# A change to a kernel

A Trainium2 kernel in Tile. Each change is traced through the code before it is run; then its result is given, and at the end why.

## The inputs

From the reference program:

~~~python
D_MODEL = 1024
BATCH = 1
SEQ = 512
DEPTH = 2
N_MIXERS = 2
CHUNK = 64
A_HEADS = 8
A_DK = 128
A_DV = 128
A_CONV = 5
A_W = A_HEADS * A_DK
A_VW = A_HEADS * A_DV
A_CONV_CH = 2 * A_W + A_VW
A_IN = 2 * A_W + 2 * A_VW + 4 * A_HEADS
B_HEADS = 4
B_DK = 128
B_DV = 256
B_RANK = 16
B_TAU = 16.0
B_KW = B_HEADS * B_DK
B_VW = B_HEADS * B_DV
B_IN = 2 * B_KW + 2 * B_VW + 2 * B_RANK
D_FF = 4 * D_MODEL
DEEPNORM_ALPHA = (2 * DEPTH) ** 0.25
DEEPNORM_BETA = (8 * DEPTH) ** -0.25
LN_EPS = 1e-5
RMS_EPS = 1e-6
N_A_LAYERS = (DEPTH + 1) // 2
N_B_LAYERS = DEPTH // 2
kernel_name = "hybrid_gdn_gla_deepnorm_encoder"
F32 = jnp.float32
_drawn_inputs = setup_inputs
def setup_inputs(seed: int = 0) -> dict:
    key = jax.random.key(seed)
    ks = jax.random.split(key, 20)
    nrm = jax.random.normal
    x = nrm(ks[0], (BATCH, SEQ, D_MODEL), F32)
    a_w_in = nrm(ks[1], (N_A_LAYERS, D_MODEL, A_IN), F32) * D_MODEL ** -0.5
    a_conv = nrm(ks[2], (N_A_LAYERS, A_CONV, A_CONV_CH), F32) * A_CONV ** -0.5
    a_alog = jnp.log(jax.random.uniform(ks[3], (N_A_LAYERS, 2, A_HEADS), F32, 1.0, 16.0))
    dt = jnp.exp(jax.random.uniform(ks[4], (N_A_LAYERS, 2, A_HEADS), F32, math.log(1e-3), math.log(1e-1)))
    a_dt_bias = dt + jnp.log(-jnp.expm1(-dt))
    a_norm_g = 1.0 + 0.02 * nrm(ks[5], (N_A_LAYERS, A_DV), F32)
    a_w_out = nrm(ks[6], (N_A_LAYERS, A_VW, D_MODEL), F32) * (A_VW ** -0.5 * DEEPNORM_BETA)
    b_w_in = nrm(ks[7], (N_B_LAYERS, D_MODEL, B_IN), F32) * D_MODEL ** -0.5
    b_gate_w2 = nrm(ks[8], (N_B_LAYERS, 2, B_RANK, B_KW), F32) * B_RANK ** -0.5
    b_gate_b = 0.1 * nrm(ks[9], (N_B_LAYERS, 2, B_KW), F32)
    b_norm_g = 1.0 + 0.02 * nrm(ks[10], (N_B_LAYERS, B_DV), F32)
    b_w_out = nrm(ks[11], (N_B_LAYERS, B_VW, D_MODEL), F32) * (B_VW ** -0.5 * DEEPNORM_BETA)
    ln1_g = 1.0 + 0.02 * nrm(ks[12], (DEPTH, D_MODEL), F32)
    ln1_b = 0.02 * nrm(ks[13], (DEPTH, D_MODEL), F32)
    mlp_w1 = nrm(ks[14], (DEPTH, D_MODEL, D_FF), F32) * D_MODEL ** -0.5
    mlp_w2 = nrm(ks[15], (DEPTH, D_FF, D_MODEL), F32) * (D_FF ** -0.5 * DEEPNORM_BETA)
    ln2_g = 1.0 + 0.02 * nrm(ks[16], (DEPTH, D_MODEL), F32)
    ln2_b = 0.02 * nrm(ks[17], (DEPTH, D_MODEL), F32)
    return {"x": x, "a_w_in": a_w_in, "a_conv": a_conv, "a_alog": a_alog, "a_dt_bias": a_dt_bias,
            "a_norm_g": a_norm_g, "a_w_out": a_w_out, "b_w_in": b_w_in, "b_gate_w2": b_gate_w2,
            "b_gate_b": b_gate_b, "b_norm_g": b_norm_g, "b_w_out": b_w_out, "ln1_g": ln1_g,
            "ln1_b": ln1_b, "mlp_w1": mlp_w1, "mlp_w2": mlp_w2, "ln2_g": ln2_g, "ln2_b": ln2_b}
def setup_inputs(seed=0):
    import zlib
    import numpy as np
    out = dict(_drawn_inputs(seed))
    spreads = {}
    factors = {'a_norm_g': 8.0, 'b_gate_b': 6.308, 'b_norm_g': 8.0}
    for name, (base, spread) in spreads.items():
        noise = np.random.default_rng([zlib.crc32(name.encode()), seed]).standard_normal(out[name].shape)
        drawn = base * np.exp(spread * noise) if base else spread * noise
        out[name] = __import__('jax').numpy.asarray(drawn.astype(out[name].dtype))
    for name, factor in factors.items():
        out[name] = (out[name] * factor).astype(out[name].dtype)
    return out
~~~

## The kernel

This version passes the check below. Parts that the changes do not touch are left out, as marked.

~~~python
import contextlib
import math
import numpy as np
import concourse.bass as bass
from concourse import mybir
from concourse.masks import make_identity
F32 = mybir.dt.float32
F32R = mybir.dt.float32r
BF16 = mybir.dt.bfloat16
F16 = mybir.dt.float16
AF = mybir.ActivationFunctionType
ALU = mybir.AluOpType
AX = mybir.AxisListType
PSUM = bass.MemoryType.PSUM
P = 128
S = 512
D = 1024
KT = D // P
NT = S // P
# ... lines 20 to 23 left out
class Ctx:
    def __init__(self, tc, nc, pools):
        self.tc, self.nc = tc, nc
        self.const, self.big, self.wst, self.whl, self.small = pools
# ... lines 28 to 30 left out
        self.xth = self.xtl = self.xt = None
# ... lines 32 to 34 left out
    def dma(self, out, in_):
        self.dma_i += 1
        eng = self.nc.sync
        eng.dma_start(out, in_)
    def exp_ln_after(self, ins):
        with self.tc.issue_after(ins.ins):
            self.nc.scalar.preload_act_table_set("natural_log_exp_and_others")
# ... lines 42 to 49 left out
        last = traced[-1]
# ... lines 51 to 63 left out
            self.psum = {tag: es.enter_context(self.tc.tile_pool(name="ps" + tag, bufs=n, space=PSUM))
                         for tag, n in bufs.items()}
            yield
    def bank(self, shape, dt, name, tag):
        return self.psum[tag].tile(list(shape), dt, name=name, tag=tag)
    def split(self, src, shape, pool=None):
        nc = self.nc
        if pool is None:
            hi = self.whl.tile(shape, F32R, name="wh", tag="wh")
            lo = self.whl.tile(shape, F32R, name="wl", tag="wl")
        else:
            if len(pool) == 2:
                both = pool[0].tile([P, 4, 512], F32R, name="wb", tag=pool[1], bufs=3)
                hi, lo = both[:, 0:2, :], both[:, 2:4, :]
                nc.scalar.copy(hi, src)
                self.low = nc.vector.tensor_tensor(lo, src, hi.bitcast(F32), ALU.subtract)
                return hi, lo
            pool, hi, lo, bufs = pool
            hi = pool.tile(shape, F32R, name=hi, tag=hi, bufs=bufs)
            lo = pool.tile(shape, F32R, name=lo, tag=lo, bufs=bufs)
        nc.scalar.copy(hi, src)
        self.low = nc.vector.tensor_tensor(lo, src, hi.bitcast(F32), ALU.subtract)
        return hi, lo
    def split_by_dma(self, src, shape):
        nc = self.nc
        hi = self.whl.tile(shape, F32R, name="wh", tag="wh")
        lo = self.whl.tile(shape, F32R, name="wl", tag="wl")
        nc.scalar.copy(hi, src)
        nc.scalar.mul(lo, hi.bitcast(F32), -1.0)
        nc.gpsimd.dma_start(lo, src, accum_op=ALU.add)
        return hi, lo
    def wcols(self, w, c0, n=P, pool=None, by_dma=False):
        st = self.wst.tile([P, KT, n], F32, name="wst", tag="wst")
        self.dma(st, w[:, c0:c0 + n].rearrange("(k p) n -> p k n", p=P))
        return self.split_by_dma(st, [P, KT, n]) if by_dma else self.split(st, [P, KT, n], pool)
    def wrows(self, w, r0, c0, pool=None):
        st = self.wst.tile([P, 2, 512], F32, name="wst", tag="wst")
        self.dma(st, w[r0:r0 + 2 * P, c0:c0 + 512].rearrange("(k p) n -> p k n", p=P))
        return self.split(st, [P, 2, 512], pool)
    def mm3(self, ps, ah, al, bh, bl, start, stop, stick=False, **kw):
        mm = self.nc.tensor.matmul
        mm(ps, ah, bh, start=start, stop=False, **kw)
        with self.tc.high_priority() if stick else contextlib.nullcontext():
            mm(ps, ah, bl, start=False, stop=False, **kw)
            mm(ps, al, bh, start=False, stop=stop, **kw)
# ... lines 109 to 112 left out
        hi = both[:, :, :n * times]
# ... lines 114 to 123 left out
    def proj_cm(self, w, c0, tag, n=P, name="pj", parts=None):
        wh, wl = parts or self.wcols(w, c0, n)
        ps = self.bank([P, S], F32, name=name, tag=tag)
# ... lines 127 to 146 left out
        self.xth = self.big.tile([P, KT, S], F32R, name="xth", tag="xth")
        self.xtl = self.big.tile([P, KT, S], F32R, name="xtl", tag="xtl")
    def xpose(self, t, src, tags=("tp",), qs=(0, 1), warm=None):
# ... lines 150 to 170 left out
        src = self.xt[t]
# ... lines 172 to 178 left out
        st = self.small.tile([P, 2, 6], F32, name="bst", tag="bst1", bufs=3)
# ... lines 180 to 210 left out
    def load_ln(self, g, b, tile, after=None):
# ... lines 212 to 220 left out
    def layernorm(self, z, out, par, last=False, split=1):
        nc = self.nc
        w = 512 // split
        st = self.small.tile([P, 2 * split, 6], F32, name="bst", tag=f"bst{split}", bufs=(4, 3, 2)[split])
# ... lines 225 to 267 left out
    def out_last(self, w, ks, lhs, z, tags, par, homes=None, xtags=("tp",), late=0, room=None):
# ... lines 269 to 273 left out
        def part(t, hf, js):
# ... lines 275 to 279 left out
            for i in js:
                ah, al = lhs(ks[i], sl)
                wh, wl = ws[hf][i // 2]
# ... lines 283 to 303 left out
def mlp(c, w1, w2, g, b, left, before=None, out=None):
    tc, nc = c.tc, c.nc
    V, A, T = nc.vector, nc.scalar, nc.tensor
    G = 4
    GF = FF // G // P
    HF = GF // 2
    HT = S // 2
    with c.banks(pj=2, X=2, Y=2, Z=2), tc.tile_pool(name="mlp", bufs=2) as pool:
# ... lines 312 to 323 left out
        def raw():
            return pool.tile([P, 2, 512], F32, name="w2r", tag="w2r", bufs=8)
        def load(gi, i, j, after=None):
            for q in range(2):
                load_part(gi, i, j, q, after)
        def load_part(gi, i, j, q, after=None):
            blocks[i, j, q] = t = raw()
            r = (gi * GF + i * HF + 2 * q) * P
            ins = nc.sync.dma_start(t, w2[r:r + 2 * P, 512 * j:512 * j + 512].rearrange("(k p) n -> p k n", p=P))
# ... lines 333 to 342 left out
        def combos():
            f = lambda t: t.bitcast(F32)
            tmp = pool.tile([P, 2, HF, HT], F32, name="tx", tag="h", bufs=3)
            u, v = tmp[:, 0], tmp[:, 1]
            a12, a21, a22 = x_block(0, 1), x_block(1, 0), x_block(1, 1)
            op = {1: x_block(0, 0), 2: a12, 4: a22}
            def pair_of(i, src, dst):
                A.copy(dst[0], src)
                V.tensor_tensor(dst[1], src, f(dst[0]), ALU.subtract)
                op[i] = dst
            def diff(out, a, b):
                V.tensor_tensor(out, f(a[0]), f(b[0]), ALU.subtract)
                V.tensor_tensor(out, out, f(a[1]), ALU.add)
                V.tensor_tensor(out, out, f(b[1]), ALU.subtract)
            def neg(out, a, b):
                V.scalar_tensor_tensor(out, a, -1.0, f(b[0]), ALU.mult, ALU.subtract)
                V.tensor_tensor(out, out, f(b[1]), ALU.subtract)
            diff(v, a22, a21)
            yield op
            pair_of(5, v, t_pair(0))
            yield op
            diff(u, op[1], a21)
            yield op
            neg(v, u, a22)
            yield op
            pair_of(6, v, t_pair(1))
            yield op
            if before:
                for t in range(NT):
                    c.affine(t, lnp)
                    yield op
            neg(v, v, a12)
            yield op
            pair_of(3, v, t_pair(2))
            yield op
            while not_done:
                yield op
            pair_of(7, u, a21)
        def urgent():
            return tc.high_priority()
        def pairs(op, hs):
# ... lines 384 to 388 left out
                    raws[n, i] = t = c.wst.tile([P, KT, P], F32, name="wst", tag="wst")
# ... lines 390 to 392 left out
            def half(n, i, k):
                return raws[n, i][:, K * k:K * k + K, :]
            def halves(i, j, t):
                ws[i], ws[j] = [[x[:, K * k:K * k + K, :] for x in t] for k in range(2)]
            def first(n):
# ... lines 398 to 410 left out
            def bank():
                return c.bank([P, S], F32, name="pq", tag="pj")[:, :HT]
# ... lines 413 to 461 left out
        def pair(src, where="ah"):
            return c.split(src, [P, HF, HT], pool=ring(where))
        def add(t, hf, ps, op=ALU.add, cs=slice(0, 512)):
# ... lines 465 to 491 left out
        def seconds(hs, tail):
            seq = [(gi, i) for gi in range(G - 1) for i in (1, 2, 5, 6, 7, 3, 4)]
            left = {}
            def operand(gi, i):
                a11, a12, a21, a22 = quarters(hs[gi])
# ... lines 497 to 517 left out
            for m, (gi, i) in enumerate(seq):
# ... lines 519 to 525 left out
                for u in range(4):
                    q, j = divmod(u, 2)
                    wh, wl = parts[gi, i][q]
                    ah, al = left[gi, i]
                    sl = slice(j * P, (j + 1) * P)
# ... lines 531 to 552 left out
        def last(gi, hs):
            a, ws = {}, {}
            def home(tag, shape):
                if tag == "wst":
                    return c.wst.tile(shape, F32R, name=tag, tag=tag)
# ... lines 558 to 560 left out
            def two(x, shape, hi, lo):
                hi, lo = home(hi, shape), home(lo, shape)
# ... lines 563 to 591 left out
            def part(ps, t, hf, ks, cs=slice(0, 512)):
                sl = slice(t % 2 * P, t % 2 * P + P)
                for k in ks:
                    wh, wl = ws[4 * hf + k // 2]
# ... lines 596 to 599 left out
            for t in range(NT):
                pss = [c.bank([P, 512], F32, name="pl", tag="YZX"[(2 * t + hf) % 3]) for hf in range(2)]
                end = out is not None and t == NT - 1
                for k0 in (0, HF) if t == 0 else (0,):
                    for hf in range(2):
# ... lines 605 to 612 left out
                        else:
                            part(pss[hf], t, hf, range(HF))
                            if hf and out is None:
# ... lines 616 to 619 left out
                c.layernorm(c.xh(t), c.xh(t), par, last=out is not None or t == NT - 1, split=1 + end)
                if end:
                    for hf, q in enumerate((nc.sync, nc.scalar)):
                        q.dma_start(out[t * P:(t + 1) * P, 512 * hf:512 * hf + 512], c.xh(t)[hf])
                elif out is not None:
# ... lines 625 to 628 left out
        if before:
            rows = iter(pool.tile([P, 4, 4, P], F32, name="yt", tag="h", bufs=3)[:, i] for i in range(4))
            c.cols = (c.cols[0], lambda: next(rows))
        between = {}
        for j, t in enumerate(left):
            for q, run in enumerate(c.xposes(t, "Y", "Z")):
                between[(2, 4 * q) if j == len(left) - 1 else (0, 4 + 3 * q)] = run
        with c.in_order(mybir.EngineType.PE), c.in_order(mybir.EngineType.Pool):
            hs = {0: h}
            tail = last(G - 1, hs)
            units = seconds(hs, tail)
            halves = c.proj_halves(specs, between)
            for f, ps in enumerate(halves):
# ... lines 642 to 646 left out
            combo = combos()
            def run(n):
                for _ in range(n):
                    next(combo, None)
            op = next(combo)
# ... lines 652 to 654 left out
            for f in range(4, GF):
                nw = c.wcols(w1, (f + 1) * P) if f + 1 < GF else None
                run(1 if f == 6 else 2)
                done = feature(f, h, w)
                w = nw
                if f in (4, 5):
                    load_part(0, 1, 1, f % 2, done)
                if f == 5:
                    load(0, 1, 0, acts[-1])
                if f == 6:
                    next(units)
                    next(work)
            not_done.clear()
            for _ in combo:
                pass
            with c.in_order(mybir.EngineType.Activation):
                for _ in work:
                    next(units)
                next(units, None)
            par.extend(c.load_ln(g, b, ln_tile(), acts[-1]))
            for _ in tail:
                pass
def load_x(c, x, tags, zero):
    c.new_xt()
    c.new_x()
    for t in range(NT):
        c.dma(c.xt[t], x[t * P:(t + 1) * P, :])
    idle = c.bank([P, S], F32, name="idle", tag="pj")
    def warm(n=1):
        for _ in range(n):
# ... lines 685 to 689 left out
def sel_masks(c, pool, tmp, mark):
# ... lines 691 to 693 left out
    for w in (1, 2, 4, 8, 16, 32, 64, 128):
        f = tmp().rearrange("p (a b) -> p a b", b=w)
        first = nc.gpsimd.memset(f, 1.0)
        if w == 1:
            c.after(first, mark)
# ... lines 699 to 714 left out
B_H, B_DV = 4, 256
class GlaConst:
    def __init__(self, c, pool, gate_b, norm_g, cols, ln):
        self.pool = pool
        self.load = lambda: (c.ln_cols(cols, *ln), self.fetch(c, pool, gate_b, norm_g))
    def fetch(self, c, pool, gate_b, norm_g):
        nc = c.nc
        self.gb = pool.tile([P, 2, B_H], F32, name="gb", bufs=1)
        ins = nc.gpsimd.dma_start(self.gb, gate_b.rearrange("n (h p) -> p n h", p=P), allow_slow_non_contiguous=True)
        c.after(ins, c.low)
        self.ngb = pool.tile([P, 2, B_H], F32, name="ngb", bufs=1)
        nc.gpsimd.tensor_scalar(self.ngb, self.gb, -1.0, None, ALU.mult)
        self.gcol = pool.tile([P, B_DV // P], F32, name="gcol", bufs=1)
        ins = nc.gpsimd.dma_start(self.gcol, norm_g.rearrange("(i p) -> p i", p=P), allow_slow_non_contiguous=True)
        c.after(ins, c.low)
def gla(c, gc, w_in, gate_w2, w_out, cols):
    tc, nc = c.tc, c.nc
    H = B_H
    with c.banks(ac=2, tp=2, X=2, Y=2), tc.tile_pool(name="gla", bufs=2) as pool, \
            tc.tile_pool(name="keep", bufs=1, space=bass.MemoryType.DRAM) as keep:
        o_tiles = {}
        def o_pair(hs):
            if hs not in o_tiles:
                names = (("oth", "otl"), ("c7", "c3"))[hs]
                o_tiles[hs] = [pool.tile([P, KT // 2, S], F32R, name=("oth", "otl")[i], tag=names[i], bufs=1) for i in range(2)]
            return o_tiles[hs]
        gst = c.wst.tile([P, KT, 32], F32, name="gst", tag="wst")
        base = 2 * H * P + 2 * H * B_DV
        c.dma(gst, w_in[:, base:base + 32].rearrange("(k p) n -> p k n", p=P))
        specs = [(c.stack(gst, 3), "gps", "ac")]
        specs += [(c.wcols(w_in, c0), nm, "XY"[nm == "pjk"]) for c0, nm in ((0, "pjq"), (H * P, "pjk"))]
        with c.in_order(mybir.EngineType.PE):
            gps, *qk0 = c.proj_halves(specs, dict(zip(((2, 0), (2, 4)), c.xposes(NT - 1, "tp", "tp"))))
        low = slice(64, 96)
        gl3 = pool.tile([P, S], F32R, name="gl3", tag="gl3", bufs=1)
        nc.scalar.copy(gl3, gps)
        nc.vector.tensor_tensor(gl3[low, :], gps[low, :], gl3[low, :].bitcast(F32), ALU.subtract)
        w2f = c.wst.tile([P, 2, S], F32, name="w2f", tag="wst")
        nc.gpsimd.memset(w2f, 0.0)
        for d in range(2):
            for i in range(4):
                r = 32 * i + 16 * d
                c.dma(w2f[r:r + 16, d, :], gate_w2[d])
        low = slice(32, 64)
        w23 = pool.tile([P, 2, S], F32R, name="w23", tag="w23", bufs=1)
        nc.scalar.copy(w23, w2f)
        nc.vector.tensor_tensor(w23[low], w2f[low], w23[low].bitcast(F32), ALU.subtract)
        g = (gl3, w23, gc.gb, gc.ngb, gc.gcol)
        heads = [GlaHead(c, pool, h, w_in, g, gc.masks, o_pair) for h in range(H)]
        z = []
        kept = keep.tile([S, D], F32, name="kept")
        for t in range(NT):
            c.dma(kept[t * P:(t + 1) * P, :], c.xt[t])
        lhs = lambda k, sl: tuple(t[:, k % 4, sl] for t in o_pair(k // 4))
        early = list(range(KT // 2))
        vr = GlaValues(c, pool, w_in, heads)
        with c.in_order(mybir.EngineType.PE):
            list(heads[0].qk(qk0))
# ... lines 773 to 780 stand in the diff
                c.new_xt()
                for t in range(NT):
                    c.dma(c.xt[t], kept[t * P:(t + 1) * P, :])
                    z.append(c.xh(t))
                yield from c.out_pieces(w_out, early, lhs, z, ("X", "Y"))
            work = stream()
# ... lines 787 to 805 stand in the diff
            behind(99)
        c.new_x()
        return c.out_last(w_out, list(range(KT // 2, KT)), lhs, z, ("X", "Y"), cols,
# ... lines 809 to 889 stand in the diff
        def fetch(t, i, j, q, add):
            rows = slice((4 * i + 2 * q) * P, (4 * i + 2 * q + 2) * P)
            v0 = 2 * B_H * P + (h + j) * B_DV
            for n, c0 in enumerate((v0, v0 + B_H * B_DV)):
                dst = t[:, :, n * B_DV:(n + 1) * B_DV]
                src = self.w_in[rows, c0:c0 + B_DV].rearrange("(k p) n -> p k n", p=P)
                if add:
                    G.dma_start(dst, src, accum_op=ALU.add)
# ... lines 898 to 924 stand in the diff
            if i == 1:
                X = [c.bank([P, 2 * B_DV], F32, name="pjv", tag="X") for _ in range(2)]
            elif i in (2, 5):
                Y = [c.bank([P, 2 * B_DV], F32, name="pjv", tag="Y") for _ in range(2)]
            bk = Y if i in (2, 5, 3) else X
            for un in range(4):
                q, j = divmod(un, 2)
                if nx and j == 0:
                    split(nx, q)
                    nn = {2: 6, 5: 7, 6: 4, 7: 3}.get(nx if nx != 2 else None)
                    if i == 1:
                        pass
                    if nx == 5:
                        load(6, q)
                        load(7, q)
                    elif nx == 6:
                        load(4, q)
                    elif nx == 7:
                        load(3, q)
                if j == 1:
                    next(first, None)
                wh, wl = ws[i, q]
                ah, al = self.op[i]
                sl = slice(j * P, (j + 1) * P)
                for k in (2 * q, 2 * q + 1):
                    c.mm3(bk[j], ah[:, k, sl], al[:, k, sl], wh[:, k % 2, :], wl[:, k % 2, :],
                          i in (1, 2, 5) and k == 0, k == 3, skip_group_check=True)
                if q:
                    with c.tc.high_priority():
                        if i == 1:
                            A.copy(vs[0][:, j, :], X[j])
                        elif i == 2:
                            V.tensor_tensor(vs[0][:, j, :], vs[0][:, j, :], Y[j], ALU.add)
                        elif i == 5:
                            A.mul(vs[1][:, 2 + j, :], Y[j], -1.0)
                        elif i == 6:
                            A.mul(vs[1][:, j, :], X[j], -1.0)
                        elif i == 7:
                            V.tensor_tensor(vs[1][:, 2 + j, :], vs[1][:, 2 + j, :], X[j], ALU.subtract)
                        elif i == 4:
                            A.copy(vs[0][:, 2 + j, :], X[j])
                        else:
                            V.tensor_tensor(vs[1][:, j, :], vs[1][:, j, :], Y[j], ALU.subtract)
                if i == order[-1] and un == 3:
                    for x in vs:
                        last = A.activation(x[:, :, B_DV:], x[:, :, B_DV:], AF.Silu)
                    c.exp_ln_after(last)
                yield
class GlaHead:
# ... lines 974 to 979 stand in the diff
        c, h = self.c, self.h
        V, A = c.nc.vector, c.nc.scalar
        gl3, w23, gb, ngb, _ = self.consts
        if d == 0:
            self.F = self.pool.tile([P, 2, S], F32, name="F", tag="F", bufs=2)
        ps = c.bank([P, S], F32, name="lg", tag="tp")
        c.nc.tensor.matmul(ps, w23[:, d, h * P:(h + 1) * P], gl3, start=True, stop=True)
        e = self.t2("ge", 1)
        A.activation(e, ps, AF.Abs, bias=gb[:, d, h:h + 1])
        A.activation(e, e, AF.Exp, scale=-1.0)
        A.activation(e, e, AF.Ln, bias=1.0)
        r = self.t2("gr", 1)
        A.activation(r, ps, AF.Relu, bias=ngb[:, d, h:h + 1], scale=-1.0)
        V.tensor_tensor(r, r, e, ALU.add)
        A.activation(self.F[:, 1 - d, :], r, AF.Exp, scale=-1.0 / 16.0)
    def qk(self, ps=None):
        c, h = self.c, self.h
        A = c.nc.scalar
        self.q, self.k = self.t2("q"), self.t2("k")
        for i, (t, nm) in enumerate(((self.q, "pjq"), (self.k, "pjk"))):
            if ps is None:
                wh, wl = c.wcols(self.w_in, (i * B_H + h) * P, by_dma=False)
                bk = c.bank([P, S], F32, name=nm, tag="XY"[i])
                for k in range(KT):
                    c.mm3(bk, wh[:, k, :], wl[:, k, :], c.xth[:, k, :], c.xtl[:, k, :], k == 0, k == KT - 1)
                    if k % 2:
                        if k == KT - 1:
# ... lines 1007 to 1010 left out
    def keep(self, i, t, ps):
        if i == 0:
            self.c.nc.scalar.mul(t, ps, float(P) ** -0.5)
        else:
            self.c.nc.scalar.copy(t, ps)
    def levels(self):
        c, pool, q, k = self.c, self.pool, self.q, self.k
        V, A, T = c.nc.vector, c.nc.scalar, c.nc.tensor
        t2 = self.t2
        F = self.F
# ... lines 1021 to 1028 left out
        def score(kh, qh):
            ps = c.bank([P, NT, P], F32, name="scp", tag="ac")
            for n in range(NT):
                sl = slice(n * P, (n + 1) * P)
                T.matmul(ps[:, n, :], kh[:, sl], qh[:, sl], start=True, stop=True)
# ... lines 1034 to 1037 left out
        A.mul(k2, k, 2.0)
        s = 1
        while s < P:
            qh = t2("qh")
            V.tensor_tensor(blk(qh, s), blk(q, s), diag(F, s), ALU.mult)
# ... lines 1043 to 1048 left out
            def bc(i, half, idx):
                return blk(F[:, i, :], s)[:, :, half, idx:idx + 1].to_broadcast([P, nb, s])
            for i in range(2):
                e = blk(E[:, i, :], s)[:, :, i, :]
                if s == 1:
                    A.copy(e, bc(1 - i, 1 - i, 0))
                else:
                    V.tensor_tensor(e, e, bc(1 - i, 1 - i, (1 - i) * (s - 1)), ALU.mult)
            a = F[:, 0, :]
            x = bass.AP(a.tensor, a.offset + s, [list(a.ap[0]), [2 * s, nb], [S - 1, 2], [0, s]])
            V.tensor_tensor(diag(F, s), diag(F, s), x, ALU.mult)
            yield s
            ps = score(kh, qh)
            if s == 1:
                A.copy(sc, ps)
                V.copy_predicated(sc, bm(0), score(k2, q))
            elif s < FREE:
                V.copy_predicated(sc, bm(s), ps)
            else:
                for a in range(0, P, s):
# ... lines 1069 to 1075 stand in the diff
        t2 = self.t2
        F, E = self.F, self.E
        kd, qd = [], []
        for d in range(2):
            x = t2(("ge", "gr")[d], 1)
            V.tensor_tensor(x, k, E[:, d, :], ALU.mult)
# ... lines 1082 to 1092 stand in the diff
            o = pool.tile([P, NT, P], F32, name=f"kdt{d}", tag=f"kdt{d}", bufs=1)
            A.copy(o, ps)
            kt.append(o)
        states = [{}, {}]
        cur = [None, None]
# ... lines 1098 to 1104 stand in the diff
                nw = pool.tile([P, B_DV], F32, name=f"st{d}", tag=f"st{d}", bufs=3)
                if cur[d] is None:
# ... lines 1107 to 1120 stand in the diff
            for i, (l, r) in enumerate(mm):
                T.matmul(ops, l, r, start=i == 0, stop=i == len(mm) - 1)
            o = pool.tile([P, B_DV], F32, name="o", tag="o", bufs=4)
            A.copy(o, ops)
            A.activation(ops, o, AF.Square, accum_out=self.ss[:, n:n + 1])
            self.ob[n] = o
    def norm(self):
        c, h = self.c, self.h
        V, A, T = c.nc.vector, c.nc.scalar, c.nc.tensor
        gcol = self.consts[-1]
        rs = c.small.tile([P, NT], F32, name="rs", tag="rs")
        c.rsqrt(rs, self.ss, NT, 1.0 / B_DV, RMS_EPS)
        for n, o in self.ob.items():
            V.scalar_tensor_tensor(o, o, rs[:, n:n + 1], self.vs[:, n, B_DV:], ALU.mult, ALU.mult)
        for i in range(2):
# ... lines 1136 to 1138 left out
            hi, lo = [t[:, 2 * h % 4 + i, :].rearrange("p (n t) -> p n t", n=NT) for t in self.o_pair(h // 2)]
            A.mul(hi, ps, gcol[:, i:i + 1])
            V.scalar_tensor_tensor(lo, ps, gcol[:, i:i + 1], hi.bitcast(F32), ALU.mult, ALU.subtract)
A_H = 8
NEG = -1e30
class GdnConst:
    def __init__(self, c, pool, pz, w_in, a_log, dt_bias, conv_w, norm_g, behind):
        self.c, self.pool = c, pool
        nc = c.nc
        G, V = nc.gpsimd, nc.vector
# ... lines 1149 to 1157 left out
        with c.in_order(mybir.EngineType.Pool):
            self.gates(w_in, a_log, dt_bias, conv_w, norm_g, behind)
            self.masks()
    def tri(self, t, d, strict, keep, drop):
        G = self.c.nc.gpsimd
        first = G.memset(t, keep)
        G.affine_select(out=t, in_=t, compare_op=ALU.is_gt if strict else ALU.is_ge, fill=drop, base=0,
                        pattern=[[1 - 2 * d, P]], channel_multiplier=2 * d - 1)
        return first
    def masks(self):
        c, pool = self.c, self.pool
        G = c.nc.gpsimd
        self.idb = pool.tile([P, P], BF16, name="idb", bufs=1)
        G.tensor_copy(self.idb, c.ident)
        self.idh = pool.tile([P, P], F16, name="idh", bufs=1)
        G.tensor_copy(self.idh, c.ident)
        self.mi = [pool.tile([P, P], BF16, name=f"mi{d}", bufs=1) for d in range(2)]
        for d in range(2):
            t = pool.tile([P, P], F32, name="tri", tag="sn", bufs=10)
            self.tri(t, d, False, 0.0, NEG)
            G.tensor_copy(self.mi[d], t)
        self.nd = pool.tile([P, P], F16, name="nd", bufs=1)
        G.tensor_scalar(self.nd, c.ident, -1.0, 1.0, ALU.mult, ALU.add)
# ... lines 1181 to 1184 left out
        for w in (4, 8, 16, 32, 64):
            f = pool.tile([P, P], F32, name="blk", tag="sn", bufs=10)
            G.memset(f, 1.0)
            fv = f.rearrange("p (a b) -> p a b", b=w)
            G.affine_select(out=fv, in_=fv, compare_op=ALU.is_ge, fill=0.0, base=0,
                            pattern=[[-w, P // w], [0, w]], channel_multiplier=1)
            G.affine_select(out=fv, in_=fv, compare_op=ALU.is_ge, fill=0.0, base=w - 1,
                            pattern=[[w, P // w], [0, w]], channel_multiplier=-1)
            if w == 4:
                G.tensor_copy(self.same4, f)
                G.tensor_tensor(self.nd4, f, c.ident, ALU.subtract)
            else:
                m = pool.tile([P, NT, P], F16, name=f"off{w // 2}", bufs=1)
                G.tensor_tensor(m, f.unsqueeze(1).to_broadcast([P, NT, P]), prev.unsqueeze(1).to_broadcast([P, NT, P]),
# ... lines 1199 to 1202 left out
        G.tensor_copy(ic, c.ident.rearrange("p (b c) -> p b c", c=4))
        n = P // 4
        while n > 1:
            n //= 2
            G.tensor_tensor(ic[:, :n, :], ic[:, :n, :], ic[:, n:2 * n, :], ALU.add)
        self.ic = pool.tile([P, 4], F16, name="icc", bufs=1)
        G.tensor_copy(self.ic, ic[:, 0, :])
        sf = pool.tile([6, 2, P], F32, name="self", tag="E", bufs=2)
        G.memset(sf, 0.0)
        for s in range(3):
            G.affine_select(out=sf, in_=sf, compare_op=ALU.not_equal, fill=1.0, base=-2 * s,
                            pattern=[[-1, 2], [0, P]], channel_multiplier=1)
        self.sel = pool.tile([6, 2, P], BF16, name="sel", bufs=1)
        G.tensor_copy(self.sel, sf)
    def gates(self, w_in, a_log, dt_bias, conv_w, norm_g, behind):
        c, pool = self.c, self.pool
        nc = c.nc
        G, V = nc.gpsimd, nc.vector
        M = 4 * A_H
# ... lines 1222 to 1227 left out
        st = c.wst.tile([P, KT, M], F32, name="bst", tag="wst")
        b0 = 4 * A_H * P
        c.dma(st, w_in[:, b0:b0 + M].rearrange("(k p) n -> p k n", p=P))
        cw = pool.tile([120, P], F32, name="cw0", tag="sn", bufs=10)
        c.after(G.dma_start(cw, conv_w.rearrange("k (t p) -> (k t) p", p=P)), c.marks[1])
        G.dma_start(bia, dt_bias.rearrange("d h -> (d h)").partition_broadcast(P))
        G.dma_start(coef[:, H2:], a_log.rearrange("d h -> (d h)").partition_broadcast(P))
        G.dma_start(self.ng, norm_g.unsqueeze(1), allow_slow_non_contiguous=True)
        with c.tc.issue_after(behind.ins):
            ws = c.stack(st, 1)
            k0 = c.wcols(w_in, A_H * P)
            nc.scalar.activation(coef[:, H2:], coef[:, H2:], AF.Exp)
        V.memset(coef[:, :H2], 1.0)
        c.after(self.tri(self.cum[0], 0, False, 1.0, 0.0), c.low)
# ... lines 1242 to 1249 left out
        nc.scalar.copy(yr, ps[:2 * M, :])
# ... lines 1251 to 1275 left out
        self.last = V.tensor_tensor(y, y, bc(coef, M), ALU.mult)
        self.lnb = y[:, :, 0:H2].rearrange("p n (d h) -> p n d h", d=2)
        gps = c.bank([P, 4, NT, 8], F32, name="gcp", tag="ac")
        for d in range(2):
            src = y[:, :, 16 + 8 * d:24 + 8 * d]
# ... lines 1281 to 1283 left out
        self.tot = pool.tile([P, NT, 2, 8], F32, name="tot", bufs=1)
# ... lines 1285 to 1289 left out
def gdn(c, w_in, conv_w, a_log, dt_bias, norm_g, w_out, ln_g, ln_b, x, gc):
    tc, nc = c.tc, c.nc
    with c.banks(ch=2, pj=3, tp=1, ac=2), tc.tile_pool(name="gdn", bufs=1) as pool:
# ... lines 1293 to 1296 left out
        last = load_x(c, x, ("ac", "ch", "tp"), pz[64])
        g = GdnConst(c, pool, pz, w_in, a_log, dt_bias, conv_w, norm_g, last)
        hi = [c.big.tile([P, 2, S], F32R, name=f"oh{t}", tag=f"xt{t}") for t in range(NT)]
        lo = [pool.tile([P, S], F32R, name="ol", tag="ol", bufs=A_H) for h in range(A_H)]
        heads = [GdnHead(c, pool, g, h, w_in, hi[h // 2][:, h % 2, :], lo[h]) for h in range(A_H)]
# ... lines 1302 to 1318 left out
        T = 41
# ... lines 1320 to 1356 left out
class GdnHead:
    def __init__(self, c, pool, g, h, w_in, ohi, olo):
        self.c, self.pool, self.g, self.h, self.w_in, self.ohi, self.olo = c, pool, g, h, w_in, ohi, olo
    def t2(self, name, bufs, dt=F32):
# ... lines 1361 to 1363 left out
    def bank(self, name, dt=F32, shape=(P, NT, P), tag="ac"):
        return self.c.bank(shape, dt, name, tag)
# ... lines 1366 to 1369 left out
    def conv(self, a, ps, ci):
        V, A, g = self.c.nc.vector, self.c.nc.scalar, self.g
        A.mul(a, ps, g.cw[:, 2, ci:ci + 1])
        for k in (0, 1, 3, 4):
            d = k - 2
            lo, hi = max(0, -d), S - max(0, d)
            V.scalar_tensor_tensor(a[:, lo:hi], ps[:, lo + d:hi + d], g.cw[:, k, ci:ci + 1], a[:, lo:hi],
                                   ALU.mult, ALU.add)
    def project(self, done):
        c, pool, g, h = self.c, self.pool, self.g, self.h
        A = c.nc.scalar
# ... lines 1381 to 1385 left out
        for i, ci in enumerate((A_H + h, h, 2 * A_H + h, 3 * A_H + h)):
            if h == 0 and i == 0:
                ps = g.k0
            else:
                wh, wl = c.wcols(self.w_in, ci * P)
# ... lines 1391 to 1408 left out
    def rows(self, done):
        c, pool, g, h = self.c, self.pool, self.g, self.h
        V, A, T = c.nc.vector, c.nc.scalar, c.nc.tensor
# ... lines 1412 to 1427 left out
        A.activation(lnr, ssp, AF.Ln, bias=g.eps[:, 0:1])
        rw = c.small.tile([P, NT, 2], F32, name="rw", tag="rw")
        c0 = c.small.tile([P, NT, 2], F32, name="c0", tag="c0")
# ... lines 1431 to 1450 left out
        A.activation(self.heps, self.heps, AF.Exp, bias=g.eps[:, 1:2])
        self.ew = c.small.tile([P, NT, 2], F32, name="neg", tag="neg")
# ... lines 1453 to 1458 left out
    def solve(self, done):
        c, pool, g, h = self.c, self.pool, self.g, self.h
        V, A, T, G = c.nc.vector, c.nc.scalar, c.nc.tensor, c.nc.gpsimd
# ... lines 1462 to 1476 left out
        eps, self.qd = [], []
# ... lines 1478 to 1490 left out
        for d, ps in enumerate(eps):
# ... lines 1492 to 1523 left out
        def half(t, s, i):
            v = t.rearrange("p (d n) (b two s) -> p d (n b) two s", d=2, two=2, s=s)
            a, b = v[:, 0:1, :, i, :], v[:, 1:2, :, 1 - i, :]
            layout = [list(q) for q in a.ap]
            layout[1] = [b.offset - a.offset, 2]
            return bass.AP(a.tensor, a.offset, layout)
# ... lines 1530 to 1556 left out
        ps = prod(ath, dd, 64, 0)
# ... lines 1558 to 1560 left out
        ps = prod(xd, pd, 64, 0)
# ... lines 1562 to 1596 left out
        ps = self.bank("ktp", tag="tp")
# ... lines 1598 to 1603 left out
    def recur(self, done):
        c, pool, g, h = self.c, self.pool, self.g, self.h
        V, A, T = c.nc.vector, c.nc.scalar, c.nc.tensor
        yield "solve", h
        yield 0.0, 1.0
        states, vns = self.states, self.vns = [{}, {}], [{}, {}]
        cur = [None, None]
# ... lines 1611 to 1662 left out
        states, vns = self.states, self.vns
# ... lines 1664 to 1672 left out
    def finish(self, done):
# ... lines 1674 to 1677 left out
        V, A, T = c.nc.vector, c.nc.scalar, c.nc.tensor
# ... lines 1679 to 1728 left out
~~~

## The check

Each version is built for the chip and then run in the instruction-level simulator with its race detector on. The run must end, and the outputs must be finite and agree with the reference within bounds. A version can fail by a data race, a semaphore race, a deadlock, NaN or inf, wrong values, a read of memory that it has not written, or a refusal by the build. The simulator fills memory that was never written with NaN and refuses most reads of bytes that still belong to an earlier tile. Tile gives a tile its slot at its first write; tiles of one tag take their slots in the order in which the code first writes them, while other ready work may be reordered; a deadlock over slots is found when the kernel is built.

## Change 1, to the kernel above

~~~diff
--- before.py
+++ after.py
@@ -773,8 +773,9 @@
             heads[0].gates(0)
             heads[0].gates(1)
             def stream():
-                yield from vr.products(0)
+                yield from vr.plain(0)
                 yield from heads[1].qk()
+                yield from vr.plain(1)
                 yield from heads[2].qk()
                 yield from vr.products(2)
                 yield from heads[3].qk()
@@ -787,19 +788,30 @@
             def behind(n):
                 for _ in range(n):
                     next(work, None)
+            vr.heads[0].vs = None
+            combos = vr.combos()
             level = heads[0].levels()
             next(level)
             behind(10)
             after = None
             for h in range(H):
                 for s in level:
-                    behind(FILL[h].get(s, 3))
-                    if s == 8 and after:
+                    behind(FILL[h].get(s, 0))
+                    if s == NORM_AT and after:
                         after()
                     if s in (16, 32) and h + 1 < H:
                         heads[h + 1].gates(s // 32)
                 level = heads[h + 1].levels() if h + 1 < H else iter(())
-                heads[h].states(behind, level)
+                steps = iter(STEPS[h])
+                def beside():
+                    units, levels = next(steps)
+                    behind(units)
+                    if h < 2 and heads[h].tick:
+                        with c.tc.issue_after(heads[h].tick.ins):
+                            next(combos, None)
+                    for _ in range(levels):
+                        next(level, None)
+                heads[h].states(beside)
                 after = heads[h].norm
             behind(2)
             after()
@@ -809,81 +821,90 @@
                           [None, (pool, "vs"), (pool, "F", "F", 2), (pool, "vs")], late=2,
                           room=lambda: pool.tile([P, 4, P], F32, name="yt", tag="kh", bufs=2))
 FREE = 32
-FILL = [{2:2,4:4,8:4,16:4,32:4,64:4},{4:2,8:2,16:2,32:2,64:2},{4:3,8:3,16:4,32:4,64:4},{4:2,8:2,16:2,32:2,64:2}]
+FILL = [{2:0,4:4,8:3,16:3,32:3,64:3},{4:4,8:3,16:3,32:3,64:3},{4:4,8:4,16:4,32:4,64:4},{4:3,8:2,16:2,32:2,64:2}]
+STEPS = [[(1,0)]*5+[(1,1)]*2+[(1,0)]]*4
+NORM_AT = 8
 class GlaValues:
-    ORDER = (1, 2, 5, 6, 7, 4, 3)
+    ORDER = (1,2,5,6,7,4,3)
     BY_DMA = ()
-    STEPS = {1: ((0, 0),), 5: ((0, 1),), 6: ((1, 1),), 4: ((1, 0),), 2: ((1, 0),), 7: ((0, 1), (1, 1)), 3: ((1, 1),)}
+    STEPS = {1: ((0, 0),), 5: ((0, 0), (0, 1)), 6: ((1, 1),), 4: ((1, 0),), 2: ((1, 0),), 7: ((0, 1), (1, 1)), 3: ((1, 1),)}
     def __init__(self, c, pool, w_in, heads):
         self.c, self.pool, self.w_in, self.heads = c, pool, w_in, heads
         self.op = {}
     def block(self, i, j):
         hk, ht = KT // 2, S // 2
         return tuple(t[:, hk * j:hk * j + hk, ht * i:ht * i + ht] for t in (self.c.xth, self.c.xtl))
-    def combos(self, spare, out):
+    def combos(self):
         c, pool, op = self.c, self.pool, self.op
-        V, A, G = c.nc.vector, c.nc.scalar, c.nc.gpsimd
+        V, A = c.nc.vector, c.nc.scalar
         f = lambda t: t.bitcast(F32)
         K2, HT = KT // 4, S // 2
         a11, a12, a21, a22 = [self.block(i, j) for i in range(2) for j in range(2)]
         op.update({1: a11, 2: a12, 4: a22})
         whole = lambda t, i: t[:, 2 * i:2 * i + 2, :].rearrange("p a (b t) -> p (a b) t", b=2)
-        n21, n22 = whole(spare, 0), whole(spare, 1)
-        u, v = whole(out, 0), whole(out, 1)
-        n12 = [pool.tile([P, K2, HT], F32, name="cn", tag=f"kdt{i}", bufs=1) for i in range(2)]
-        t = [pool.tile([P, K2, HT], F32, name="ct", tag="qd", bufs=2) for i in range(2)]
-        half = lambda x, i: x[:, i * K2:(i + 1) * K2, :]
-        def plus(out, x):
-            G.dma_start(out, x, accum_op=ALU.add)
-        def low_by_dma(lo, hi, src):
-            A.mul(lo, f(hi), -1.0)
-            plus(lo, src)
-        A.mul(n21, f(a21[1]), -1.0)
-        V.tensor_tensor(v, f(a22[0]), f(a21[0]), ALU.subtract)
-        plus(v, f(a22[1]))
-        plus(v, n21)
-        yield
-        V.tensor_tensor(u, f(a11[0]), f(a21[0]), ALU.subtract)
-        plus(u, f(a11[1]))
-        plus(u, n21)
-        A.mul(n22, f(a22[1]), -1.0)
-        yield
-        op[5] = [c.big.tile([P, KT // 2, HT], F32R, name="cb", tag=n) for n in ("xt0", "xt1")]
-        A.copy(op[5][0], v)
-        V.tensor_tensor(op[5][1], v, f(op[5][0]), ALU.subtract)
-        yield
-        op[6] = [c.big.tile([P, KT // 2, HT], F32R, name="cb", tag=n) for n in ("xt2", "xt3")]
-        for k in range(2):
-            V.scalar_tensor_tensor(t[k], half(u, k), -1.0, f(half(a22[0], k)), ALU.mult, ALU.subtract)
-            plus(t[k], half(n22, k))
-        for k in range(2):
-            A.mul(n12[k], f(half(a12[1], k)), -1.0)
-        yield
-        for k in range(2):
-            hi, lo = [half(x, k) for x in op[6]]
-            A.copy(hi, t[k])
-            low_by_dma(lo, hi, t[k])
-        yield
+        spare = pool.tile([P, NT, 2 * B_DV], F32, name="vs", tag="vs", bufs=3)
+        u, v = whole(spare, 0), whole(spare, 1)
+        def diff(out, a, b):
+            V.tensor_tensor(out, f(a[0]), f(b[0]), ALU.subtract)
+            V.tensor_tensor(out, out, f(a[1]), ALU.add)
+            V.tensor_tensor(out, out, f(b[1]), ALU.subtract)
+        def neg(out, a, b):
+            V.scalar_tensor_tensor(out, a, -1.0, f(b[0]), ALU.mult, ALU.subtract)
+            V.tensor_tensor(out, out, f(b[1]), ALU.subtract)
+        def pair_of(i, src):
+            hi, lo = op[i]
+            A.copy(hi, src)
+            V.tensor_tensor(lo, src, f(hi), ALU.subtract)
+        for i, names in ((5, ("xt0", "xt1")), (6, ("xt2", "xt3"))):
+            op[i] = [c.big.tile([P, KT // 2, HT], F32R, name="cb", tag=n) for n in names]
         home = [pool.tile([P, KT // 2, S], F32R, name=n, tag=n, bufs=1) for n in ("c7", "c3")]
         op[7], op[3] = [[whole(x, i) for i in range(2)] for x in home]
-        A.copy(op[7][0], u)
-        low_by_dma(op[7][1], op[7][0], u)
+        diff(v, a22, a21)
         yield
-        for k in range(2):
-            V.scalar_tensor_tensor(t[k], t[k], -1.0, f(half(a12[0], k)), ALU.mult, ALU.subtract)
-            plus(t[k], n12[k])
+        pair_of(5, v)
         yield
-        for k in range(2):
-            hi, lo = [half(x, k) for x in op[3]]
-            A.copy(hi, t[k])
-            low_by_dma(lo, hi, t[k])
+        diff(u, a11, a21)
         yield
+        pair_of(7, u)
+        yield
+        neg(v, u, a22)
+        yield
+        pair_of(6, v)
+        yield
+        neg(v, v, a12)
+        yield
+        pair_of(3, v)
+        yield
+    def plain(self, h):
+        c, pool = self.c, self.pool
+        A = c.nc.scalar
+        v0 = 2 * B_H * P + h * B_DV
+        vs = self.heads[h].vs = pool.tile([P, NT, 2 * B_DV], F32, name="vs", tag="vs", bufs=3)
+        ps = None
+        for q in range(KT // 2):
+            st = c.wst.tile([P, 2, 2 * B_DV], F32, name="wst", tag="wst")
+            rows = slice(2 * q * P, 2 * (q + 1) * P)
+            for i, c0 in enumerate((v0, v0 + B_H * B_DV)):
+                c.dma(st[:, :, i * B_DV:(i + 1) * B_DV], self.w_in[rows, c0:c0 + B_DV].rearrange("(k p) n -> p k n", p=P))
+            wh, wl = c.split(st, [P, 2, 2 * B_DV])
+            if ps is None:
+                ps = [c.bank([P, 2 * B_DV], F32, name="pjv", tag="XY"[t // 2]) for t in range(NT)]
+            for t in range(NT):
+                sl = slice(t * P, (t + 1) * P)
+                for j in range(2):
+                    k = 2 * q + j
+                    c.mm3(ps[t], c.xth[:, k, sl], c.xtl[:, k, sl], wh[:, j, :], wl[:, j, :], k == 0, k == KT - 1)
+                if q == KT // 2 - 1:
+                    A.copy(vs[:, t, :B_DV], ps[t][:, :B_DV])
+                    last = A.activation(vs[:, t, B_DV:], ps[t][:, B_DV:], AF.Silu)
+                    if t == NT - 1:
+                        c.exp_ln_after(last)
+                yield
     def products(self, h):
         c, pool = self.c, self.pool
         V, A, G = c.nc.vector, c.nc.scalar, c.nc.gpsimd
         heads = self.heads[h:h + 2]
-        spare = pool.tile([P, NT, 2 * B_DV], F32, name="vs", tag="vs", bufs=3) if h == 0 else None
-        for x in heads[::-1 if h else 1]:
+        for x in heads:
             x.vs = pool.tile([P, NT, 2 * B_DV], F32, name="vs", tag="vs", bufs=3)
         vs = [x.vs for x in heads]
         raw, ws = {}, {}
@@ -898,27 +919,25 @@
                 else:
                     c.dma(dst, src)
         def load(i, q):
-            if i in (5, 6, 4):
-                t = raw[1, q]
-            elif i == 1:
+            if i in (6, 4):
+                t = raw[5, q]
+            elif i == 5:
                 t = pool.tile([P, 2, 2 * B_DV], F32, name="ch", tag="ch", bufs=2)
             else:
                 t = c.wst.tile([P, 2, 2 * B_DV], F32, name="wst", tag="wst")
             for n, b in enumerate(self.STEPS[i]):
-                fetch(t, *b, q, n > 0 or i in (5, 6, 4))
+                fetch(t, *b, q, n > 0 or i in (6, 4))
             raw[i, q] = t
         def split(i, q):
             t = raw[i, q]
             ws[i, q] = c.split_by_dma(t, [P, 2, 2 * B_DV]) if i in self.BY_DMA else c.split(t, [P, 2, 2 * B_DV])
-        first = self.combos(spare, vs[1]) if h == 0 else iter(())
+        first = iter(())
         order = self.ORDER
-        for q in range(2):
-            load(1, q)
-        for q in range(2):
-            load(2, q)
+        for i in (1, 5, 2):
+            for q in range(2):
+                load(i, q)
         for q in range(2):
             split(1, q)
-            load(5, q)
         next(first, None)
         for m, i in enumerate(order):
             nx = order[m + 1] if m + 1 < len(order) else None
@@ -974,6 +993,7 @@
     def __init__(self, c, pool, h, w_in, consts, masks, o_pair):
         self.c, self.pool, self.h, self.w_in = c, pool, h, w_in
         self.consts, self.masks, self.o_pair = consts, masks, o_pair
+        self.tick = None
     def t2(self, name, bufs=2):
         return self.pool.tile([P, S], F32, name=name, tag=name, bufs=bufs)
     def gates(self, d):
@@ -1069,7 +1089,7 @@
                     b = a ^ s
                     A.copy(sc[a:a + s, :, b:b + s], ps[a:a + s, :, b:b + s])
             s *= 2
-    def states(self, behind, level):
+    def states(self, beside):
         c, pool, q, k, sc = self.c, self.pool, self.q, self.k, self.sc
         v = self.vs[:, :, :B_DV]
         V, A, T = c.nc.vector, c.nc.scalar, c.nc.tensor
@@ -1082,11 +1102,11 @@
             kd.append(x)
         for d in range(2):
             x = t2("qd")
-            V.tensor_tensor(x, q, F[:, 1 - d, :], ALU.mult)
+            self.tick = V.tensor_tensor(x, q, F[:, 1 - d, :], ALU.mult)
             qd.append(x)
         kt = []
         for d in range(2):
-            behind(1)
+            beside()
             ps = c.bank([P, NT, P], F32, name="kdp", tag="tp")
             for n in range(NT):
                 T.transpose(ps[:, n, :], kd[d][:, n * P:(n + 1) * P], c.ident)
@@ -1098,7 +1118,7 @@
         for i in range(NT - 1):
             for d in range(2):
                 if i < 2 and d == 0:
-                    behind(1)
+                    beside()
                 n = i if d == 0 else NT - 1 - i
                 ps = c.bank([P, B_DV], F32, name="stp", tag=("ac", "tp")[d])
                 T.matmul(ps, kt[d][:, n, :], v[:, n, :], start=True, stop=True)
@@ -1107,14 +1127,12 @@
                     A.copy(nw, ps)
                 else:
                     tot = F[:, 1, n * P + P - 1:n * P + P] if d == 0 else F[:, 0, n * P:n * P + 1]
-                    V.scalar_tensor_tensor(nw, cur[d], tot, ps, ALU.mult, ALU.add)
+                    self.tick = V.scalar_tensor_tensor(nw, cur[d], tot, ps, ALU.mult, ALU.add)
                 states[d][n + 1 - 2 * d] = cur[d] = nw
         self.ss = c.small.tile([P, NT], F32, name="ss", tag="ss")
         self.ob = {}
         for n in (1, 2, 0, 3):
-            behind(1)
-            if n != 1 and n != 3:
-                next(level, None)
+            beside()
             sl = slice(n * P, (n + 1) * P)
             ops = c.bank([P, B_DV], F32, name="op", tag=("ac", "tp")[n % 2])
             mm = [(sc[:, n, :], v[:, n, :])] + [(qd[d][:, sl], states[d][n]) for d in range(2) if n in states[d]]
~~~

### Trace

1. Hunks, in order.
- `stream()`: `products(0)` becomes `plain(0)`, and `plain(1)` goes in after `heads[1].qk()`. Tags vs, wst, wh/wl, PSUM X/Y.
- Driver: `FILL` default 0, norm at `NORM_AT`, new `beside` with `STEPS`, and `combos` stepped under `issue_after(heads[h].tick.ins)`.
- Constants: `FILL`, `STEPS`, and B steps for block 5 now `((0, 0), (0, 1))`.
- `combos`: no accumulating DMA; its scratch is one vs tile; op[5], op[6] in xt0..xt3, op[3], op[7] in c7/c3. Scratch in kdt and qd goes away.
- `plain`: new direct projection on four banks.
- `products`: block 1 raw in wst, block 5 raw in ch, reused for 6 and 4; `first` is empty.
- `GlaHead`: `tick`, and `states(beside)`.

2. Units of the stream. `plain` yields 4 q × 4 t = 16. `qk` yields for odd k: 4 per i, 8 in all. (The lines holding that yield and the `keep` call are partly left out; `if k % 2: if k == KT-1:` gives the count.) `products` yields 7 × 4 = 28. So plain(0) is units 1–16, qk(1) 17–24, plain(1) 25–40, qk(2) 41–48, products(2) 49–76, qk(3) 77–84, and from 85 on the `new_xt` and `out_pieces`.

3. Consumption. `behind(10)` gives 10. Head 0 steps s = 2..64 by 0+4+3+3+3+3 = 16, to 26. `states` calls `beside` 2 (kdt) + 2 (i = 0, 1 with d = 0) + 4 (outputs) = 8 times, and `STEPS[h]` has 5+2+1 = 8 entries, so `next(steps)` never runs dry. That gives 34. Head 1 resumes at s = 4 because two levels ran in states(0): 4+3·4 = 16, to 50, then 58. Head 2: 4·5 = 20, to 78, then 86. Head 3: 3+2·4 = 11, to 97, then 105.

4. Does any consumer run ahead of its producer? `v = self.vs[:, :, :B_DV]` for head 0 is at 26 ≥ 16, for head 1 at 50 ≥ 40, for head 2 at 78 ≥ 76, for head 3 later still. None reads `None` or an unwritten tile.

5. The levels of the next head read q and k at the sixth `beside`. Head 1: 26+6 = 32 ≥ 24. Head 2: 50+6 = 56 ≥ 48. Head 3: 78+6 = 84 against 84, no slack. `behind(units)` precedes `next(level, None)` in `beside`, so unit 84 has been traced by then. That unit's k is KT-1, where the branch `if k == KT - 1:` sits; whether `keep` is called before the yield is in lines left out, but a branch inside `if k % 2` on the last k fits only finishing that tile. F for the next head comes from `gates(s // 32)` at s = 16 and 32, before states. The tight case closes.

6. `combos`: eight yields, eight `beside` calls in head 0, so all operands are traced by unit 34; products(2) reads `self.op[i]` from unit 49. `op.update({1: a11, ...})` runs at the first step. At the first `beside` tick is already the qd `V.tensor_tensor`. In head 1 the generator is exhausted: `next(combos, None)` returns and the block traces nothing.

7. Shapes and algebra of `combos`. `spare[:, 0:2, :]` rearranged is [P, 4, 256], as is `block`. v = a22−a21 (hi−hi, +lo, −lo); op[5] splits it. u = a11−a21; op[7] splits it. `neg(v, u, a22)` is −u−a22, op[6]; `neg(v, v, a12)` is −v−a12, op[3]. The removed code gave the same: `plus(u, n21)` with n21 = −a21 low, `t = -u - a22 hi` plus n22, and −t − a12 with n12. v is overwritten only after `pair_of(5, v)` and `pair_of(6, v)` read it, orders Tile tracks. All operands are SBUF at partition 0, so no start-quadrant hazard in the Trainium skill's VectorE page (VectorE: DVE Perf Modes) arises.

8. Slots of vs, bufs = 3. First writes: vs0 (units 13–16), spare (head 0's first `beside`), vs1 (37–40), vs2 (unit 51, i = 1, q = 1), vs3 (unit 59, i = 5, q = 1). Could vs2 wait on something behind it? It needs the slot of vs0 or of spare back, and vs3 the other: vs0's last reader is norm(0), traced in head 1 at s = 8 (unit 41), and spare's readers end at unit 34. Neither reader depends on products(2). The later "vs" homes of `out_last` follow norm(1) and norm(2). No cycle.

9. Tags xt0..xt3: the earlier tiles are read into `kept` by DMA before the stream. They come back through `c.new_xt()` at unit 85, after products(2), the last reader of op[5] and op[6]. Tags c7/c3: `o_pair(1)` is first written in norm(2), traced after the last product. That releases op[7] and op[3] first.

10. PSUM in `plain`: `"XY"[t // 2]` takes two X and two Y banks of bufs 2 each, [P, 512] F32, one full bank apiece. qk(0)'s banks are emptied by `keep` beforehand, and qk(1) takes banks after unit 16. Each bank has one group: start at k = 0, stop at k = 7. The PSUM page's clearing of a bank's bits by a group's first matmul cannot hit a second open group here. ACT alone reads each bank after stop. Levels, gates and states use ac and tp. No conflict.

11. Operands in `plain`: stationary `c.xth[:, k, sl]` is [128, 128], moving `wh[:, j, :]` is [128, 512], N = 512. Rows 2qP..2(q+1)P match k = 2q+j. Columns v0 and v0 + B_H·B_DV give values and gates as `fetch` does. Silu goes to `vs[:, t, B_DV:]`, the half that `norm` reads. Every element of vs is written.

12. Products loads. Is block 5 still the right sum? `fetch(..., n > 0 or i in (6, 4))` writes (0,0) plainly into fresh ch, then accumulates (0,1). Formerly block 5 was block 1 plus (0,1): equal. Blocks 6 and 4 add (1,1) and (1,0) to `raw[5, q]`, and `load(6, q)` follows `split(5, q)`, `load(4, q)` follows `split(6, q)`. The DMA page warns that an accumulate must wait for the earlier write; Tile orders same-tile accesses with semaphores. Values hold.

13. wst pressure: blocks 1 and 2 now put four raws in wst before `split(1, q)`. bufs is left out. If it is below four, the block 2 loads wait for the splits of block 1, which need only their own DMAs and wh/wl slots freed by qk(2)'s matmuls. No dependency returns to block 2's load, so no cycle.

14. The `issue_after` edges point to an earlier DVE instruction, whose inputs come from matmuls of head 0's kdt and v; none waits on a combo. Space: no new tag; spare is an existing vs size (8 KiB), ch and wst keep 4 KiB tiles, and kdt and qd lose users of equal size (2 KiB).

15. Nothing found breaks. The riskiest access is head 3's k read by its first level at unit 84 with zero slack, closed by `behind(units)` standing before the level loop; next is vs2 and vs3 reusing slots, closed by the eighth `beside` in head 0 ending spare's use and norm(0) ending vs0's. Left-out lines of `qk` and unseen bufs hold the residual risk. The forecast is a pass.

Verdict before the run: it passes the check (chance of passing: 82 in 100).

### Result

The version passed the check.

## Why change 1 passed

A near version read memory that it had not written, or went out of bounds:

~~~text
RuntimeError: Attempt to read data for sbuf tensor q_10617 (id: 1392) accessed memory that's potentially conflicting with
  - q_9484 (line 1015, 
~~~

From that version to this one (the hunks that bear on the fault; 6 others are left out):

~~~diff
--- before.py
+++ after.py
@@ -793,12 +793,9 @@
             level = heads[0].levels()
             next(level)
-            behind(8)
+            behind(10)
             after = None
             for h in range(H):
                 for s in level:
                     behind(FILL[h].get(s, 0))
-                    if h == 0:
-                        next(combos, None)
-                        next(combos, None)
                     if s == NORM_AT and after:
                         after()
@@ -822,5 +822,5 @@
                           room=lambda: pool.tile([P, 4, P], F32, name="yt", tag="kh", bufs=2))
 FREE = 32
-FILL = [{2:0,4:4,8:3,16:3,32:3,64:3},{4:4,8:3,16:3,32:3,64:3},{4:4,8:3,16:3,32:3,64:3},{4:3,8:2,16:2,32:2,64:2}]
+FILL = [{2:0,4:4,8:3,16:3,32:3,64:3},{4:4,8:3,16:3,32:3,64:3},{4:4,8:4,16:4,32:4,64:4},{4:3,8:2,16:2,32:2,64:2}]
 STEPS = [[(1,0)]*5+[(1,1)]*2+[(1,0)]]*4
 NORM_AT = 8
~~~

The tightest place is head 3's q and k. `qk` creates both tiles when it starts, but `keep` writes each one whole only after its last matmul; `levels` reads them.

By the yields, `qk` of head 3 is units 77–84 of `stream()`: q is due by unit 80, k by 84. The first `next(level, None)` for head 3 stands in the sixth `beside` of head 2.

This version runs 10 units, then 16+8 for head 0, 16+8 for head 1, 20 for head 2, and six in `beside`: 84. `behind(units)` precedes the level loop, so the last unit is traced first. The order "keep, then yield" in the left-out lines is confirmed only by the pass.

The near version had `behind(8)` and 3 units at s = 8, 16, 32 and 64 of head 2: 8+24+24+16+6 = 78. Head 3's tiles existed from unit 77, but q had not been written. The message fits: reading `q_10617` touched bytes of `q_9484`, likely head 1's q, since `t2` gives q two slots. Tile tracks accesses in code order, so no semaphore makes a read wait for a write traced later. `behind(10)` adds 2 units and the four 3s raised to 4 in `FILL[2]` add 4, which makes 84. That rule comes from the language's dependency tracking; the message shows the result.

On a chip. No chip run of this version is shown, and a pass in the simulator leaves that open.

The trace in hindsight. The forecast was right. Step 5 decided it: 84 units against 84, no slack; the near version's 78 shows that this count is the real margin. A false step: 14, "whose inputs come from matmuls of head 0's kdt and v". For the first four of head 0's eight `beside` calls `tick` is the qd product, whose inputs are `q` and `F`; only the last four follow a state update. The edge still points to earlier work. Step 5 rested on the left-out `keep` call, and step 13 on the unprinted `bufs` of wst; the pass settles both for the simulator and the build.

To carry over. When a hand-stepped work stream is retimed, count the units traced before each reader and compare with the unit that finishes the tile it reads, for every head: a tile object that already exists may still be unwritten.
